# Splitting the weighted expert-row sum between the tensor engine and the vector engine for a range of rows

A Trainium2 kernel in raw Bass, reviewed for correctness before it was run.

## The reference

~~~python
import math
import jax, jax.numpy as jnp
from jax import lax
import numpy as np
D_MODEL = 1024
BATCH = 1
SEQ = 512
DEPTH = 1
DEC_BATCH = 1
DEC_SEQ = 32
PAST_LEN = 512
CHUNK = 64
CONV_W = 4
EPS = 1e-6
DN_HEADS = 8
DN_DK = 128
DN_DV = 128
DN_QK = DN_HEADS * DN_DK
DN_V = DN_HEADS * DN_DV
DN_CONV_CH = 2 * DN_QK + DN_V
LRU_WIDTH = D_MODEL
LRU_BLOCKS = 8
LRU_BDIM = LRU_WIDTH // LRU_BLOCKS
LRU_C = 8.0
PEER_HEADS = 8
PEER_NKEYS = 128
PEER_N = PEER_NKEYS * PEER_NKEYS
PEER_DK = 128
PEER_DKH = PEER_DK // 2
PEER_TOPK = 16
PEER_TOKEN_BLOCK = 128
IN_SPLITS = (DN_CONV_CH, DN_V, LRU_WIDTH, LRU_WIDTH, D_MODEL, D_MODEL, DN_HEADS, DN_HEADS)
IN_COLS = DN_CONV_CH + DN_V + 2 * LRU_WIDTH + 2 * D_MODEL + 2 * DN_HEADS
kernel_name = "hybrid_gdn_rglru_peer_stream_step"
def rmsnorm(x, g):
    xf = x.astype(jnp.float32)
    r = lax.rsqrt(jnp.mean(xf * xf, axis=-1, keepdims=True) + EPS)
    return (xf * r).astype(x.dtype) * g
def l2norm(x):
    return x * lax.rsqrt(jnp.sum(x * x, axis=-1, keepdims=True) + EPS)
def split_cols(t, sizes):
    offs = [int(o) for o in np.cumsum(sizes)[:-1]]
    return jnp.split(t, offs, axis=-1)
def causal_conv(x, buf, w, b=None):
    T = x.shape[1]
    xp = jnp.concatenate([buf.astype(x.dtype), x], axis=1)
    y = xp[:, 0:T] * w[0]
    for j in range(1, CONV_W):
        y = y + xp[:, j:j + T] * w[j]
    if b is not None:
        y = y + b
    return y, xp[:, -(CONV_W - 1):]
def gated_delta_rule(q, k, v, g, beta, S0):
    B, T, H, DK = q.shape
    L = min(CHUNK, T)
    assert T % L == 0
    nc = T // L
    def chunks(t):
        return t.reshape(B, nc, L, H, t.shape[-1]).transpose(1, 0, 3, 2, 4)
    qc, kc, vc = chunks(q), chunks(k), chunks(v)
    gc = g.reshape(B, nc, L, H).transpose(1, 0, 3, 2)
    bc = beta.reshape(B, nc, L, H).transpose(1, 0, 3, 2)
    G = jnp.cumsum(gc, axis=-1)
    incl = jnp.tril(jnp.ones((L, L), dtype=bool))
    strict = jnp.tril(jnp.ones((L, L), dtype=bool), -1)
    diff = G[..., :, None] - G[..., None, :]
    dec = jnp.where(incl, jnp.exp(jnp.where(incl, diff, 0.0)), 0.0)
    kk = jnp.einsum('cbhid,cbhjd->cbhij', kc, kc)
    A = jnp.where(strict, bc[..., :, None] * kk * dec, 0.0) + jnp.eye(L, dtype=q.dtype)
    gam = jnp.exp(G)
    rhs = jnp.concatenate([(bc * gam)[..., None] * kc, bc[..., None] * vc], axis=-1)
    sol = lax.linalg.triangular_solve(A, rhs, left_side=True, lower=True, unit_diagonal=True)
    Wm, Uv = sol[..., :DK], sol[..., DK:]
    QK = jnp.einsum('cbhid,cbhjd->cbhij', qc, kc) * dec
    qg = qc * gam[..., None]
    kend = kc * jnp.exp(G[..., -1:] - G)[..., None]
    gend = gam[..., -1]
    def step(S, inp):
        Wc, Uvc, QKc, qgc, kendc, gendc = inp
        U = Uvc - jnp.einsum('bhlk,bhkv->bhlv', Wc, S)
        o = jnp.einsum('bhlk,bhkv->bhlv', qgc, S) + jnp.einsum('bhij,bhjv->bhiv', QKc, U)
        S = gendc[..., None, None] * S + jnp.einsum('bhlk,bhlv->bhkv', kendc, U)
        return S, o
    S, o = lax.scan(step, S0, (Wm, Uv, QK, qg, kend, gend))
    o = o.transpose(1, 0, 3, 2, 4).reshape(B, T, H, vc.shape[-1])
    return o, S
def rg_lru(x, h0, w_r, b_r, w_i, b_i, lam):
    B, T, _ = x.shape
    xb = x.reshape(B, T, LRU_BLOCKS, LRU_BDIM)
    r = jax.nn.sigmoid(jnp.einsum('btnd,nde->btne', xb, w_r) + b_r).reshape(B, T, LRU_WIDTH)
    i = jax.nn.sigmoid(jnp.einsum('btnd,nde->btne', xb, w_i) + b_i).reshape(B, T, LRU_WIDTH)
    log_a = -LRU_C * r * jax.nn.softplus(-lam)
    a = jnp.exp(log_a)
    bterm = jnp.sqrt(-jnp.expm1(2.0 * log_a)) * (i * x)
    def comb(lhs, rhs):
        a1, b1 = lhs
        a2, b2 = rhs
        return a1 * a2, a2 * b1 + b2
    Acum, Bcum = lax.associative_scan(comb, (a, bterm), axis=1)
    h = Acum * h0[:, None, :] + Bcum
    return h, h[:, -1]
def peer(n, w_q, keys, u_tab, v_tab):
    B, T, D = n.shape
    N = B * T
    nb = -(-N // PEER_TOKEN_BLOCK)
    flat = jnp.pad(n.reshape(N, D), ((0, nb * PEER_TOKEN_BLOCK - N), (0, 0)))
    flat = flat.reshape(nb, PEER_TOKEN_BLOCK, D)
    def block(xb):
        m = xb.shape[0]
        q = (xb @ w_q).reshape(m, PEER_HEADS, 2, PEER_DKH)
        s = jnp.einsum('nhpc,hpkc->nhpk', q, keys).astype(jnp.float32)
        s1, i1 = lax.top_k(s[:, :, 0], PEER_TOPK)
        s2, i2 = lax.top_k(s[:, :, 1], PEER_TOPK)
        cand = (s1[..., :, None] + s2[..., None, :]).reshape(m, PEER_HEADS, PEER_TOPK * PEER_TOPK)
        top, pos = lax.top_k(cand, PEER_TOPK)
        e = (jnp.take_along_axis(i1, pos // PEER_TOPK, axis=-1) * PEER_NKEYS
             + jnp.take_along_axis(i2, pos % PEER_TOPK, axis=-1))
        gate = jax.nn.softmax(top, axis=-1).astype(xb.dtype)
        e = e.reshape(m, PEER_HEADS * PEER_TOPK)
        gate = gate.reshape(m, PEER_HEADS * PEER_TOPK)
        u = jnp.take(u_tab, e, axis=0)
        act = jax.nn.gelu(jnp.einsum('nkd,nd->nk', u, xb), approximate=False) * gate
        vv = jnp.take(v_tab, e, axis=0)
        return jnp.einsum('nk,nkd->nd', act, vv)
    out = lax.map(block, flat).reshape(nb * PEER_TOKEN_BLOCK, D)[:N]
    return out.reshape(B, T, D)
def layer(x, S0, dn_buf0, h0, lru_buf0, w_in, dn_conv_w, dn_a_log, dn_dt_bias, dn_norm_g,
          lru_conv_w, lru_conv_b, lru_w_r, lru_b_r, lru_w_i, lru_b_i, lru_lambda,
          w_branch_a, w_branch_b, w_out, ln1_g, ln2_g, peer_w_q, peer_keys, peer_u, peer_v):
    f32 = jnp.float32
    B, T, _ = x.shape
    n = rmsnorm(x, ln1_g)
    proj = n @ w_in
    qkv, z, lx, ly, ga, gb, bt, dc = split_cols(proj, IN_SPLITS)
    qkv_c, dn_buf = causal_conv(qkv, dn_buf0, dn_conv_w)
    qkv_c = jax.nn.silu(qkv_c).astype(f32)
    q, k, v = jnp.split(qkv_c, [DN_QK, 2 * DN_QK], axis=-1)
    q = l2norm(q.reshape(B, T, DN_HEADS, DN_DK)) * (DN_DK ** -0.5)
    k = l2norm(k.reshape(B, T, DN_HEADS, DN_DK))
    v = v.reshape(B, T, DN_HEADS, DN_DV)
    beta = jax.nn.sigmoid(bt.astype(f32))
    g = -jnp.exp(dn_a_log.astype(f32)) * jax.nn.softplus(dc.astype(f32) + dn_dt_bias.astype(f32))
    o, S = gated_delta_rule(q, k, v, g, beta, S0.astype(f32))
    o = rmsnorm(o, dn_norm_g.astype(f32)) * jax.nn.silu(z.astype(f32).reshape(B, T, DN_HEADS, DN_DV))
    o_a = o.reshape(B, T, DN_V).astype(x.dtype)
    lc, lru_buf = causal_conv(lx, lru_buf0, lru_conv_w, lru_conv_b)
    h, hT = rg_lru(lc.astype(f32), h0.astype(f32), lru_w_r.astype(f32), lru_b_r.astype(f32),
                   lru_w_i.astype(f32), lru_b_i.astype(f32), lru_lambda.astype(f32))
    o_b = h.astype(x.dtype) * jax.nn.gelu(ly)
    mix = jax.nn.sigmoid(ga) * (o_a @ w_branch_a) + jax.nn.sigmoid(gb) * (o_b @ w_branch_b)
    x = x + mix @ w_out
    x = x + peer(rmsnorm(x, ln2_g), peer_w_q, peer_keys, peer_u, peer_v)
    return x, S.astype(x.dtype), dn_buf, hT.astype(x.dtype), lru_buf
def setup_inputs(seed: int = 0) -> dict:
    key = jax.random.key(seed)
    ks = jax.random.split(key, 32)
    f32 = jnp.float32
    def nrm(k, shape, s):
        return jax.random.normal(k, shape, f32) * s
    a0 = jax.random.uniform(ks[17], (DEPTH, LRU_WIDTH), f32, 0.9, 0.999) ** (1.0 / LRU_C)
    dt = jnp.exp(jax.random.uniform(ks[9], (DEPTH, DN_HEADS), f32, math.log(1e-3), math.log(1e-1)))
    return {
        'x_prompt': nrm(ks[0], (BATCH, SEQ, D_MODEL), 1.0),
        'x_sample': nrm(ks[1], (DEC_BATCH, DEC_SEQ, D_MODEL), 1.0),
        'state_dn': nrm(ks[2], (DEPTH, DEC_BATCH, DN_HEADS, DN_DK, DN_DV), 0.1),
        'state_dn_conv': nrm(ks[3], (DEPTH, DEC_BATCH, CONV_W - 1, DN_CONV_CH), 1.0),
        'state_lru_h': nrm(ks[4], (DEPTH, DEC_BATCH, LRU_WIDTH), 0.5),
        'state_lru_conv': nrm(ks[5], (DEPTH, DEC_BATCH, CONV_W - 1, LRU_WIDTH), 1.0),
        'w_in': nrm(ks[6], (DEPTH, D_MODEL, IN_COLS), D_MODEL ** -0.5),
        'dn_conv_w': nrm(ks[7], (DEPTH, CONV_W, DN_CONV_CH), CONV_W ** -0.5),
        'dn_a_log': jnp.log(jax.random.uniform(ks[8], (DEPTH, DN_HEADS), f32, 1.0, 16.0)),
        'dn_dt_bias': dt + jnp.log(-jnp.expm1(-dt)),
        'dn_norm_g': 1.0 + nrm(ks[10], (DEPTH, DN_DV), 0.02),
        'lru_conv_w': nrm(ks[11], (DEPTH, CONV_W, LRU_WIDTH), CONV_W ** -0.5),
        'lru_conv_b': nrm(ks[12], (DEPTH, LRU_WIDTH), 0.02),
        'lru_w_r': nrm(ks[13], (DEPTH, LRU_BLOCKS, LRU_BDIM, LRU_BDIM), LRU_BDIM ** -0.5),
        'lru_b_r': nrm(ks[14], (DEPTH, LRU_BLOCKS, LRU_BDIM), 0.02),
        'lru_w_i': nrm(ks[15], (DEPTH, LRU_BLOCKS, LRU_BDIM, LRU_BDIM), LRU_BDIM ** -0.5),
        'lru_b_i': nrm(ks[16], (DEPTH, LRU_BLOCKS, LRU_BDIM), 0.02),
        'lru_lambda': jnp.log(a0) - jnp.log1p(-a0),
        'w_branch_a': nrm(ks[18], (DEPTH, DN_V, D_MODEL), DN_V ** -0.5),
        'w_branch_b': nrm(ks[19], (DEPTH, LRU_WIDTH, D_MODEL), LRU_WIDTH ** -0.5),
        'w_out': nrm(ks[20], (DEPTH, D_MODEL, D_MODEL), D_MODEL ** -0.5),
        'ln1_g': 1.0 + nrm(ks[21], (DEPTH, D_MODEL), 0.02),
        'ln2_g': 1.0 + nrm(ks[22], (DEPTH, D_MODEL), 0.02),
        'peer_w_q': nrm(ks[23], (DEPTH, D_MODEL, PEER_HEADS * PEER_DK), D_MODEL ** -0.5),
        'peer_keys': nrm(ks[24], (DEPTH, PEER_HEADS, 2, PEER_NKEYS, PEER_DKH), PEER_DKH ** -0.5),
        'peer_u': nrm(ks[25], (DEPTH, PEER_N, D_MODEL), D_MODEL ** -0.5),
        'peer_v': nrm(ks[26], (DEPTH, PEER_N, D_MODEL), 0.5),
        'final_g': 1.0 + nrm(ks[27], (D_MODEL,), 0.02),
    }
def reference(x_prompt, x_sample, state_dn, state_dn_conv, state_lru_h, state_lru_conv,
              w_in, dn_conv_w, dn_a_log, dn_dt_bias, dn_norm_g, lru_conv_w, lru_conv_b,
              lru_w_r, lru_b_r, lru_w_i, lru_b_i, lru_lambda, w_branch_a, w_branch_b, w_out,
              ln1_g, ln2_g, peer_w_q, peer_keys, peer_u, peer_v, final_g):
    bp = x_prompt.shape[0]
    dt = x_prompt.dtype
    xp, xs = x_prompt, x_sample
    dn_p, dnc_p, lh_p, lc_p = [], [], [], []
    dn_s, dnc_s, lh_s, lc_s = [], [], [], []
    for l in range(DEPTH):
        params = (w_in[l], dn_conv_w[l], dn_a_log[l], dn_dt_bias[l], dn_norm_g[l],
                  lru_conv_w[l], lru_conv_b[l], lru_w_r[l], lru_b_r[l], lru_w_i[l], lru_b_i[l],
                  lru_lambda[l], w_branch_a[l], w_branch_b[l], w_out[l], ln1_g[l], ln2_g[l],
                  peer_w_q[l], peer_keys[l], peer_u[l], peer_v[l])
        xp, S, db, hT, lb = layer(
            xp,
            jnp.zeros((bp, DN_HEADS, DN_DK, DN_DV), dt),
            jnp.zeros((bp, CONV_W - 1, DN_CONV_CH), dt),
            jnp.zeros((bp, LRU_WIDTH), dt),
            jnp.zeros((bp, CONV_W - 1, LRU_WIDTH), dt),
            *params)
        dn_p.append(S); dnc_p.append(db); lh_p.append(hT); lc_p.append(lb)
        xs, S, db, hT, lb = layer(xs, state_dn[l], state_dn_conv[l], state_lru_h[l], state_lru_conv[l], *params)
        dn_s.append(S); dnc_s.append(db); lh_s.append(hT); lc_s.append(lb)
    y_prompt = rmsnorm(xp, final_g)
    y_sample = rmsnorm(xs, final_g)
    new_dn_p = jnp.stack(dn_p)
    new_dn_conv_p = jnp.stack(dnc_p)
    new_lru_h_p = jnp.stack(lh_p)
    new_lru_conv_p = jnp.stack(lc_p)
    new_dn_s = jnp.stack(dn_s)
    new_dn_conv_s = jnp.stack(dnc_s)
    new_lru_h_s = jnp.stack(lh_s)
    new_lru_conv_s = jnp.stack(lc_s)
    return (y_prompt, y_sample, new_dn_p, new_dn_conv_p, new_lru_h_p, new_lru_conv_p,
            new_dn_s, new_dn_conv_s, new_lru_h_s, new_lru_conv_s)
_drawn_inputs = setup_inputs
def setup_inputs(seed=0):
    import zlib
    import numpy as np
    out = dict(_drawn_inputs(seed))
    spreads = {}
    factors = {'lru_b_r': 8.0, 'lru_b_i': 5.976, 'final_g': 3.104}
    for name, (base, spread) in spreads.items():
        noise = np.random.default_rng([zlib.crc32(name.encode()), seed]).standard_normal(out[name].shape)
        drawn = base * np.exp(spread * noise) if base else spread * noise
        out[name] = __import__('jax').numpy.asarray(drawn.astype(out[name].dtype))
    for name, factor in factors.items():
        out[name] = (out[name] * factor).astype(out[name].dtype)
    return out
~~~

## The kernel before

This version passed the check below.

Parts that the change does not touch are left out, as marked.

~~~python
from contextlib import ExitStack
import concourse.bass as bass
import numpy as np
from concourse import mybir
F32 = mybir.dt.float32
F32R = mybir.dt.float32r
I32 = mybir.dt.int32
U32 = mybir.dt.uint32
ALU = mybir.AluOpType
ACT = mybir.ActivationFunctionType
AX_X = mybir.AxisListType.X
ds = bass.ds
P = 128
D = 1024
KC = D // P
TP, TS = 512, 32
NT = TP + TS
HALF = NT // 2
NTILE = TP // P
H = 8
CW = 4
HIST = CW - 1
# ... lines 23 to 27 left out
EPS = 1e-6
LRU_C = 8.0
NKEYS = 128
TOPK = 16
LEVELS = 7
RING = 4
SLOTS = 8
NEG = -3.0e38
QUARTERS = P // TS
SPREAD = H // QUARTERS
GROUP_CHUNKS = {"lx": KC, "ly": KC, "ga": KC, "gb": KC, "branch_b": KC, "z": KC, "qkv": 3 * KC}
N_STREAM = sum(GROUP_CHUNKS.values())
def trunk_program(nc, a, o):
    ctx = ExitStack()
    with ctx:
        def sb(name, shape, dt=F32):
            return ctx.enter_context(nc.sbuf_tensor(name, shape, dt))
        def sem(name):
            return ctx.enter_context(nc.semaphore(name))
# ... lines 47 to 80 left out
        def rounded(name, at, *dims):
            with ExitStack() as before:
                if at:
                    before.enter_context(nc.sbuf_tensor(f"before_{name}", [P, at], F32))
                return before.enter_context(nc.sbuf_tensor(name, [P, *dims], F32R))
        RINGS = 8704
        TD = RINGS + 7 * 2 * D
        STATE = 34816
        TAIL = 39168
        WHI = TAIL + RING * KC * P
# ... lines 91 to 105 left out
        LRU = T0 + 6 * D
# ... lines 107 to 139 left out
        NB = KC * (P + TS)
        mix_b, n2t_b, q_b = ([view(j * NB, KC, n) for n in (P, P, P, P + TS)] for j in range(3))
        W2 = KC * N2
        NG = view(0, KC, NP2)
        LC, LA = view(KC * NP2, KC, N2), view(KC * NP2 + W2, KC, N2)
        o3 = KC * NP2 + 2 * W2
        VB = view(o3, KC // 2, N2)
# ... lines 147 to 151 left out
        LI, LT = view(TD + 3 * D, KC, N2), view(TD + 3 * D + W2, KC, N2)
# ... lines 153 to 163 left out
        NDIAG = len(diag)
# ... lines 165 to 181 left out
        ps = ctx.enter_context(nc.psum_tensor("ps", [P, 8, 512], F32))
# ... lines 183 to 293 left out
        x2_ready = sem("x2_ready")
        n2_sq = sem("n2_sq")
        n2_root = sem("n2_root")
        n2_rcp = sem("n2_rcp")
        n2_ready = sem("n2_ready")
        n2_tr = sem("n2_tr")
        n2_copied = sem("n2_copied")
        pick_step = sem("pick_step")
        shift_ready = sem("shift_ready")
        gate_exp = sem("gate_exp")
        idx_ready = sem("idx_ready")
        gate_ready = sem("gate_ready")
        slot_free = sem("slot_free")
        row_in = [sem(f"row_in{s}") for s in range(SLOTS)]
        dot_ready = sem("dot_ready")
        gelu_ready = sem("gelu_ready")
        diag_ready = sem("diag_ready")
        share_ready = sem("share_ready")
        packed = sem("packed")
        qsp_zero = sem("qsp_zero")
        fin_step = sem("fin_step")
        fin_copy = sem("fin_copy")
        fin_sq = sem("fin_sq")
        fin_root = sem("fin_root")
        y_ready = sem("y_ready")
        y_out = sem("y_out")
        small_out = sem("small_out")
        block = ctx.enter_context(nc.Block())
        PARAMS = [(ident, "ident"), (upper, "upper"), (lvl, "lvl"), (fold, "fold"),
                  (iota16, "iota16"), (dn_w, "dn_conv_w"), (lru_w, "lru_conv_w"),
                  (lru_b, "lru_conv_b"), (b_r, "lru_b_r"), (b_i, "lru_b_i"), (lam, "lru_lambda"),
                  (h0, "state_lru_h"), (dn_hist, "state_dn_conv"), (lru_hist, "state_lru_conv"),
                  (dn_g, "dn_norm_g"), (w_ba, "w_ba")]
        N_PARAMS = 16 * (len(PARAMS) + 4)
        SHIFT = 2 * KC
        starts = np.cumsum([0] + list(GROUP_CHUNKS.values())).tolist()
        CH_LX, CH_LY, CH_GA, CH_GB, CH_BB, CH_Z, CH_QKV, CH_BA = starts
        PR_GATE = CH_GA
        PR_GA, PR_GB, PR_BB, PR_Z, PR_QKV, PR_BA = (c + SHIFT for c in starts[2:])
        N_LX = KC
        CONVS = N_LX + 3 * KC
        NPAIR = TOPK // 2
        PICK_AT = (1, 4, 7)
        LAG = 1
        NS = (NTILE * H + SPREAD) * TOPK
        VLAG = 3
        NPICK = NTILE * H + SPREAD
        PICKS = 19
        PICK_HALVES = 5
        NCH = 3 * KC + 2
        CH_WOUT, CH_G2, CH_WQ, CH_KEYS = KC, 2 * KC, 2 * KC + 1, 3 * KC + 1
        def rows(t):
            return TS if isinstance(t, int) and t == NTILE else P
        def uses(k):
            return k * 16
        HG = H // 2
        GROUPS = [(g, slice(g * HG, (g + 1) * HG)) for g in range(2)]
# ... lines 351 to 356 left out
        def wait_apart(eng, sem_, value, constant):
            if not isinstance(value, int):
                value = eng.compute_val(value)
            eng.wait_ge(constant, 1)
            eng.wait_ge(sem_, value)
        def chain(eng, sem_, base, constant=None):
            n = [0]
            def link(ins):
                n[0] += 1
                ins.then_inc(sem_, 1)
                if constant is not None:
                    wait_apart(eng, sem_, base + n[0], constant)
                else:
                    eng.wait_ge(sem_, base + n[0])
            return link, n
        def act_of(t, j):
            m = td[min(t, 3)][:, j * KC:(j + 1) * KC, :]
            return m[:, :, P:P + TS] if t == NTILE else m[:, :, 0:P]
        def unit_of(u, j):
# ... lines 376 to 388 left out
        def used_after(c):
            return sum(src not in ("g2", "gate") for src, _, _ in feed[:c + 1])
        def chunk_done(u, i):
            return used_after(chunk_at(u, i))
        def group_done(i):
            return used_after(group_at(i))
        def landed(c):
            return uses(N_STREAM // RING + c // RING + 1)
        def freed(p):
            if p < KC:
                return conv_ready, CONVS + p + 1
            if p < 3 * KC:
                return g_gate, p - KC + 1
            if p < 6 * KC:
                return g_evac, p - 3 * KC + 1
            if p < 8 * KC:
                n, bb = divmod(p - 6 * KC, 2)
                return (g_bb, n + 1) if bb else (g_evac, 3 * KC + n + 1)
            return conv_ready, CONVS + p - 7 * KC + 1
        def group_bank(p):
            return 2 + p % 6
        def bank_heads(g, j, L):
            return ps[0:L, 2 + 3 * g + j, :].rearrange("p (h i) -> p h i", h=HG)
        PA, PB, PC = range(3)
        def levels(t):
            return (rows(t) - 1).bit_length()
        def solved(t):
            return 11 + 4 * (levels(t) - 1)
        NG2 = 9 * KC + 2
        BD, BT, feed = [], [], []
        stages = 0
        for u in range(NTILE):
            if u == 2:
                BG = stages
                stages += 87
                feed += [("stream", CH_LX + n, BG + n) for n in range(KC)]
                feed += [("gate", j, BG + 17) for j in range(2)]
                for first, at in ((CH_GA, 18), (CH_Z, 26), (CH_LY, 34)):
# ... lines 427 to 440 left out
        FIRST = BD[1]
        PACE = [(1, 104, BD[1], BG), (104, 200, BG, BD[2]), (200, 239, BD[2], BD[3]), (239, 367, BD[3], stages)]
# ... lines 443 to 458 left out
        def trunk(delta, tail, second):
# ... lines 460 to 464 left out
            return Weave(parts)
        def ends(kk):
            if kk >= NS:
                return NTILE, kk - NS
            return kk // P - 1, kk % P if kk >= P else -1
        @block.sync
        def _(sp):
# ... lines 472 to 480 left out
            for dst, name in ((alog, "dn_a_log"), (dtb, "dn_dt_bias")):
                sp.dma_start(dst[:], a[name].broadcast_to([P, H])).then_inc(params_in, 16)
            sp.dma_start(state[False][:], a["state_dn"]).then_inc(state_in, 16)
            sp.wait_ge(n_ready, KC)
            sp.dma_start(a["spill_n"], n_t[:, :, N1:NT]).then_inc(n_spilled, 16)
# ... lines 486 to 520 left out
            def loads():
# ... lines 522 to 533 left out
                for s in range(3):
                    sp.wait_ge(stg_out[s], uses(2 * KC))
                sp.dma_start(td[3][:, 3 * KC:6 * KC, :], a["spill3"][:, 3 * KC:6 * KC, :]).then_inc(qkv_in, 16)
                yield BT[2] + 10
# ... lines 538 to 542 left out
                sp.dma_start(o["dn_p"], state[True][:, :, :]).then_inc(dn_out, 16)
                sp.dma_start(o["dn_s"], state[False][:, :, :]).then_inc(dn_out, 16)
            def put(q, row):
                sp.dma_start(a["spill3"][:, row, :], stg[q % 3]).then_inc(stg_out[q % 3], 16)
# ... lines 547 to 566 left out
            for kk in range(NS):
# ... lines 568 to 572 left out
                if kk == 3 * P + 1:
                    sp.wait_ge(n2_ready, norms(3))
                    sp.wait_ge(dot_ready, 3 * P // 2)
                    for q in range(QUARTERS):
                        sp.dma_start(n2p[q * TS:(q + 1) * TS, :], n2s[0:TS, :]).then_inc(packed, 16)
            sp.wait_ge(y_out, uses(NTILE + 1))
            sp.wait_ge(small_out, uses(2))
            sp.wait_ge(dn_out, uses(2))
        @block.tensor
        def _(pe):
# ... lines 583 to 632 left out
            def delta(t, g, b):
                L, NL, E = rows(t), levels(t), solved(t)
                hs = GROUPS[g][1]
                S = state[L == P]
# ... lines 637 to 741 left out
            def tail(u, b):
                N = width(u)
# ... lines 744 to 811 left out
            def second_sums():
# ... lines 813 to 822 left out
                for n in range(KC):
                    yield BG + n
                    if n == 0:
                        pe.wait_ge(sc_copied, 2)
                        pe.wait_ge(ng_in, uses(2))
                        pe.wait_ge(ng_zero, 1)
                    product(n, n, NG, NP2)
# ... lines 830 to 847 left out
                        pe.wait_ge(g_b, KC)
                    product(6 * KC + 2 * n + 1, 4 * KC + 3 + 2 * n, LI, N2)
                for m in range(3 * KC):
                    yield BG + 60 + m
                    product(8 * KC + m, 6 * KC + 2 + m, NG, NP2)
            def second_lru():
                yield stages
            def open_sum(t):
                L = rows(t)
                src = x2s if t == NTILE else x2
                if t:
                    pe.wait_ge(fin_sq, t)
                for half in range(2):
                    mm = pe.matmul(ps[0:L, half, :], ident[0:L, 0:L], src[0:L, half * 512:(half + 1) * 512],
                                   start=True, stop=False)
                mm.then_inc(x2_taken, 1)
            def add_row(k):
                L = rows(k // P)
                pe.wait_ge(diag_ready, k + 1)
                for half in range(2):
                    mm = pe.matmul(ps[0:L, half, :], diag[k % NDIAG][:, 0:L],
                                   ring[k % SLOTS][:, D + half * 512:D + (half + 1) * 512],
                                   start=False, stop=k % P == P - 1 or k == NS - 1)
                mm.then_inc(slot_free, 1)
            flow = trunk(delta, tail, (second_sums(), second_lru()))
            flow.to(FIRST)
            for kk in range(NS + VLAG):
                flow.to(stage_at(kk))
                k = kk - VLAG
                if k >= 0:
                    if k % P == 0:
                        open_sum(k // P)
                    add_row(k)
        @block.scalar
        def _(act):
            def evac(j, pr, s, held):
                act.wait_ge(prod_ready, pr + 1)
                if held:
                    act.wait_ge(conv_ready, j - 1)
                act.copy(xpad[s % 2][:, HIST:HIST + N1], ps[:, s, 0:N1]).then_inc(pad_ready, 1)
                act.copy(hist1[:, ds(j, 1), :].rearrange("p o n -> p (o n)"), ps[:, s, N1 - HIST:N1]
                         ).then_inc(prod_used, 1)
            def row(m, c):
                return m[:, ds(c, 1), :].rearrange("p o n -> p (o n)")
            for c in range(KC):
                act.wait_ge(x_in[c], 16)
                act.activation(sq_x[:, c, :], x_t[:, c, :], ACT.Square).then_inc(sq_done, 1)
            act.wait_ge(ssq_done, 1)
            act.wait_ge(bg_zero, 1)
            act.activation(rstd1.rearrange("p (b n) -> p b n", b=2), both(0), ACT.Sqrt, scale=1.0 / D,
                           bias=eps_col[:, 0:1]).then_inc(root_done, 1)
            def split(c, quad=None):
                more, slot = divmod(c, RING)
                act.wait_ge(chunk_in[slot], uses(more + 1) if quad is None else uses(quad + (more + 1)))
                act.copy(w_hi[c % 2][:, :, :], wring[slot]).then_inc(hi_ready, 1)
            for c in range(KC):
                act.wait_ge(n_ready, c + 1)
                act.copy(n_hi[:, c, :], n_t[:, c, 0:N1]).then_inc(n_hi_ready, 1)
            split(0)
            split(1)
            act.wait_ge(sp_x, 1)
            act.activation(spl[:, :], spx[:, :], ACT.Abs).then_inc(sp_abs, 1)
            act.wait_ge(sp_abs, 1)
            act.activation(spl[:, :], spl[:, :], ACT.Exp, scale=-1.0).then_inc(sp_abs, 1)
            act.activation(alog[:, :], alog[:, :], ACT.Exp)
            act.wait_ge(sp_abs, 2)
            act.activation(spl[:, :], spl[:, :], ACT.Ln, bias=1.0).then_inc(sp_log, 1)
            act.activation(beta[:, :, :], bg[:, :, 0:H], ACT.Sigmoid).then_inc(sp_log, 1)
            def conv_group(first, last, ch0, pr0, split_last, silu):
# ... lines 917 to 921 left out
                def quad(i, first_quad, splits):
                    for s in range(RING):
                        j = i * RING + s
                        evac(j, j + (pr0 - first), s, first > 0 or not first_quad or s > 1)
                        if s < splits:
                            split(s + 2, i + (ch0 - first) // RING)
# ... lines 928 to 961 left out
            for n in range(KC):
                act.activation(row(lru_th, n), row(lru_a, n), ACT.Tanh, scale=cn[:, ds(n, 1)]).then_inc(lru_tanh, 1)
            for n in range(KC):
                act.wait_ge(lru_tanh, n + 1)
                act.activation(row(lru_a, n), row(lru_a, n), ACT.Exp, scale=cn[:, ds(n, 1)]).then_inc(lru_exp, 1)
            act.wait_ge(n_spilled, 16)
            group(CH_GA, through(0, ACT.Sigmoid))
            for n in range(KC):
                act.wait_ge(lru_one, n + 1)
                act.activation(row(lru_th, n), row(lru_th, n), ACT.Sqrt, scale=-1.0).then_inc(lru_root, 1)
            group(CH_GB, through(1, ACT.Sigmoid))
            group(CH_BB, lambda n, slot: None)
# ... lines 974 to 979 left out
            def delta(t, g, b):
                L, NL, E = rows(t), levels(t), solved(t)
# ... lines 982 to 989 left out
                elif t == 2:
                    act.wait_ge(conv_used, 6 * KC)
                    for s in range(3):
                        act.wait_ge(stg_out[s], uses(2 * KC))
                elif t == 3:
                    act.wait_ge(qkv_in, 16)
                elif t == NTILE:
                    act.wait_ge(d_os, nth(t - 1, g))
                act.activation(sq_q[:, hs, 0:L], q[:, hs, :], ACT.Square)
                act.activation(sq_k[:, hs, 0:L], k[:, hs, :], ACT.Square).then_inc(d_sq, 1)
                yield b + 1
                act.wait_ge(d_bc, nth(t, g))
# ... lines 1002 to 1019 left out
                for lv in range(1, NL):
                    yield b + 9 + 4 * lv
                    act.wait_ge(d_p, nth_level(t, lv, g))
                    act.copy(pmat[0:L, hs, 0:L], bank(PB)[:, :, 0:L]).then_inc(d_pc, 1)
                yield b + E + 3
                act.wait_ge(d_u, nth(t, g))
                act.activation(umat[0:L, hs, :], bank(PA), ACT.Identity, scale=-1.0).then_inc(d_uc, 1)
                yield b + E + 5
                act.wait_ge(d_os, nth(t, g))
# ... lines 1029 to 1040 left out
            def tail(u, b):
                N = width(u)
# ... lines 1043 to 1085 left out
            def second_sums():
                def halo(j, p, c):
# ... lines 1088 to 1092 left out
                    old = lru_hist[:, j, :] if j < KC else dn_hist[:, j - KC, :]
                    act.copy(x[:, HIST + N1:SMP0], old).then_inc(pad_ready, 1)
                def through(j, n, q, p, c, func):
                    act.wait_ge(tw_used, group_done(c))
                    if q >= 3:
                        act.wait_ge(stg_out[q % 3], uses(q // 3))
                    x = ps[:, group_bank(p), :]
                    act.activation(td[2][:, j * KC + n, :], x[:, HIST:HIST + P], func)
# ... lines 1101 to 1133 left out
                def silu(m):
                    q = 3 * KC + m
                    act.wait_ge(conv_ready, CONVS + KC + m + 1)
                    act.wait_ge(stg_out[q % 3], uses(q // 3))
                    y = yc[m % 2]
                    act.activation(td[2][:, q, :], y[:, 0:P], ACT.Silu)
# ... lines 1140 to 1147 left out
            def second_lru():
                yield BG + 20
                act.wait_ge(g_gate, 2 * KC)
                for half in range(2):
                    if half:
                        yield BG + 21
                    for n in range(4 * half, 4 * half + 4):
                        ins = act.activation(LT[:, n, :], LA[:, n, :], ACT.Tanh, scale=cn[:, n:n + 1])
                    ins.then_inc(g_tanh, 1)
                for half in range(2):
                    yield BG + 22 + half
                    act.wait_ge(g_tanh, half + 1)
                    for n in range(4 * half, 4 * half + 4):
                        ins = act.activation(LA[:, n, :], LA[:, n, :], ACT.Exp, scale=cn[:, n:n + 1])
                    ins.then_inc(g_exp, 1)
                for half in range(2):
                    yield BG + 26 + half
                    act.wait_ge(g_one, half + 1)
                    m = LT[:, 4 * half:4 * half + 4, :]
                    act.activation(m, m, ACT.Sqrt, scale=-1.0).then_inc(g_root, 1)
            def pick_gates(n):
                act.wait_ge(shift_ready, n + 1)
                act.activation(gexp[:, :], gexp[:, :], ACT.Exp).then_inc(gate_exp, 1)
            def finish_sums(t):
                L = rows(t)
                act.wait_ge(slot_free, min((t + 1) * P, NS))
                if t:
                    act.wait_ge(y_out, uses(t))
                acc = ps[0:L, 0:2, :].rearrange("p b n -> p (b n)")
                act.copy(fin[0:L, :], acc).then_inc(fin_copy, 1)
                act.wait_ge(fin_copy, t + 1)
                act.activation(acc, acc, ACT.Square, accum_out=ssum[0:L, 0:1]).then_inc(fin_sq, 1)
            def finish_root(t):
                L = rows(t)
                act.wait_ge(fin_sq, t + 1)
                act.activation(ssum[0:L, 1:2], ssum[0:L, 0:1], ACT.Sqrt, scale=1.0 / D,
                               bias=eps_col[0:L, 0:1]).then_inc(fin_root, 1)
            def store(t):
                act.wait_ge(y_ready, t + 1)
                act.dma_start(o["y"][t * P:t * P + rows(t), :], fin[0:rows(t), :]).then_inc(y_out, 16)
            def diag_pair(u):
                L = rows(2 * u // P)
                eye = ident[:, :] if L == P else fold[:, :]
                act.wait_ge(share_ready, u + 1)
                for k in (2 * u, 2 * u + 1):
                    if k >= NDIAG:
                        act.wait_ge(slot_free, k - NDIAG + 1)
                    act.activation(diag[k % NDIAG][:, 0:L], eye, ACT.Identity, scale=share[u % 4][:, k % 2:k % 2 + 1]
                                   ).then_inc(diag_ready, 1)
            flow = trunk(delta, tail, (second_sums(), second_lru()))
            flow.to(FIRST)
            for n in range(LAG):
                pick_gates(n)
            for kk in range(NS + VLAG + 6):
                t, k = ends(kk)
                if k == VLAG:
                    finish_sums(t)
                if kk % 2 and kk < NS:
                    u = kk // 2
                    act.wait_ge(dot_ready, u + 1)
                    act.activation(gelu_d[u % 4][:, :], dots[u % 4][:, :], ACT.Gelu).then_inc(gelu_ready, 1)
                if kk % 2 and 0 < kk // 2 <= NS // 2:
                    diag_pair(kk // 2 - 1)
                flow.to(stage_at(kk))
                n = kk // TOPK + LAG
                if n < NPICK and kk % TOPK == PICK_AT[1] + 1:
                    pick_gates(n)
                if k == VLAG + 1:
                    finish_root(t)
                if k == VLAG + 3:
                    store(t)
        @block.gpsimd
        def _(pool):
            def lower(first, last):
                with pool.Fori(first // RING, last // RING) as i:
                    for s in range(RING):
                        pool.wait_ge(hi_ready, i * RING + (s + 1))
                        pool.tensor_tensor(w_lo[s][:, :, :], wring[s], w_hi[s % 2][:, :, :].bitcast(F32), ALU.subtract
                                           ).then_inc(lo_ready, 1)
            for c in range(KC):
                pool.wait_ge(n_hi_ready, c + 1)
                pool.tensor_tensor(n_lo[:, c, :], n_t[:, c, 0:N1], n_hi[:, c, :].bitcast(F32), ALU.subtract
                                   ).then_inc(n_lo_ready, 1)
            lower(0, CH_BA)
            pool.wait_ge(lru_done, 1)
            pool.memset(state[True][:, :, :], 0.0).then_inc(state_zero, 1)
            for kk in range(NS):
                if kk % TOPK == 0:
                    pool.wait_ge(idx_ready, kk // TOPK + 1)
                if kk >= SLOTS:
                    pool.wait_ge(slot_free, kk - SLOTS + 1)
                pool.indirect_dma_start(
                    out=ring[kk % SLOTS], out_offset=None, in_=a["uv"],
                    in_offset=bass.IndirectOffsetOnAxis(ap=idx[:, kk:kk + 1], axis=0),
                ).then_inc(row_in[kk % SLOTS], 16)
        @block.vector
        def _(dve):
            def row(m, c):
                return m[:, ds(c, 1), :].rearrange("p o n -> p (o n)")
            dve.memset(ones[:, :], 1.0).then_inc(ones_ready, 1)
            dve.memset(bg[:, :, :], 0.0)
            for s in range(2):
                dve.memset(xpad[s][:, 0:HIST], 0.0)
            dve.memset(eps_col[:, :], EPS).then_inc(bg_zero, 1)
            dve.wait_ge(root_done, 1)
            dve.wait_ge(ln_in, 16)
            dve.reciprocal(rstd1, rstd1).then_inc(rstd_done, 1)
            dve.wait_ge(rstd_done, 1)
            for c in range(KC):
# ... lines 1257 to 1263 left out
            dve.wait_ge(bg_ready, 1)
            dve.tensor_scalar(spx[:, 0:KC], lam[:, :], -1.0, None, ALU.mult)
            dve.tensor_tensor(spx[:, KC:].rearrange("p (t h) -> p t h", h=H), bg[:, :, H:2 * H],
                              dtb[:, :].unsqueeze(1).broadcast_to([P, NTILE + 1, H]), ALU.add).then_inc(sp_x, 1)
            dve.wait_ge(sp_log, 2)
            dve.scalar_tensor_tensor(out=spx[:, :], in0=spx[:, :], scalar=0.0, in1=spl[:, :],
                                     op0=ALU.max, op1=ALU.add).then_inc(sp_sum, 1)
            dve.wait_ge(sp_sum, 1)
            dve.tensor_scalar(cn[:, :], spx[:, 0:KC], -LRU_C, None, ALU.mult)
            dve.scalar_tensor_tensor(out=glog[:, :].rearrange("p (t h) -> p t h", h=H),
                                     in0=spx[:, KC:].rearrange("p (t h) -> p t h", h=H), scalar=-1.0,
                                     in1=alog[:, :].unsqueeze(1).broadcast_to([P, NTILE + 1, H]),
                                     op0=ALU.mult, op1=ALU.mult).then_inc(g_ready, 1)
            def conv(j, w, s, held, bias=None, dst=None):
                dve.wait_ge(pad_ready, j + 1)
                if held:
                    dve.wait_ge(conv_used, j - (N_LX + 1))
                x, y = xpad[s], ycv[s]
                if bias is None:
                    ins = dve.tensor_scalar(y, x[:, 0:N1], w[:, 0:1], None, ALU.mult)
                else:
                    ins = dve.tensor_scalar(y, x[:, 0:N1], w[:, 0:1], bias, ALU.mult, ALU.add)
# ... lines 1286 to 1296 left out
            with dve.Fori(0, KC // 2) as i:
                for s in range(2):
# ... lines 1299 to 1302 left out
                    dve.scalar_tensor_tensor(out=row(lru_th, n), in0=lru_v[s], scalar=1.0, in1=row(lru_th, n),
                                             op0=ALU.add, op1=ALU.mult).then_inc(lru_one, 1)
            with dve.Fori(0, KC) as n:
                A, I = row(lru_a, n), row(lru_i, n)
# ... lines 1307 to 1340 left out
            def delta(t, g, b):
                L, NL, E = rows(t), levels(t), solved(t)
                hs = GROUPS[g][1]
                z, q, k = (act_of(t, j) for j in (2, 3, 4))
                S = state[L == P]
# ... lines 1346 to 1385 left out
                dve.wait_ge(d_p, nth_level(t, 0, g))
                dve.tensor_tensor(tinv[0:L, hs, 0:L], eye, bank(PB)[:, :, 0:L], ALU.subtract).then_inc(d_t, 1)
                dve.wait_ge(d_t, nth_level(t, 0, g))
                blocks(1)
# ... lines 1390 to 1423 left out
            def tail(u, b):
                N = width(u)
# ... lines 1426 to 1440 left out
                dve.wait_ge(tw_used, chunk_done(u, CH_G2 - 1))
                dve.wait_ge(xt_in, uses(u + 1))
                dve.tensor_tensor(x2, ps[:, 5:7, :].rearrange("p b n -> p (b n)"), x2, ALU.add).then_inc(x2_ready, 1)
                if u == 3:
                    dve.wait_ge(xs_in, 16)
                    dve.tensor_tensor(x2s[0:TS, :], ps[0:TS, 2:4, :].rearrange("p b n -> p (b n)"), x2s[0:TS, :],
                                      ALU.add).then_inc(x2_ready, 1)
                yield b + 19
                dve.wait_ge(n2_root, u + 1)
# ... lines 1450 to 1464 left out
            def second_sums():
# ... lines 1466 to 1502 left out
                for n in range(KC):
# ... lines 1504 to 1506 left out
                    dve.wait_ge(g_evac, 3 * KC + n + 1)
                    dve.wait_ge(stg_out[q % 3], uses(q // 3))
                    x, gate_b = ps[:, group_bank(6 * KC + 2 * n + 1), :], sg[n % 2]
                    dve.tensor_tensor(td[2][:, KC + n, :], x[:, 0:P], gate_b[:, 0:P], ALU.mult)
# ... lines 1511 to 1514 left out
            def second_lru():
# ... lines 1516 to 1518 left out
                for half in range(2):
# ... lines 1520 to 1525 left out
                    dve.scalar_tensor_tensor(out=half_of(LT, half), in0=flat, scalar=1.0, in1=half_of(LT, half),
                                             op0=ALU.add, op1=ALU.mult).then_inc(g_one, 1)
                    if half == 0:
                        dve.wait_ge(g_one, 1)
# ... lines 1530 to 1535 left out
                for n in range(KC):
# ... lines 1537 to 1540 left out
                    dve.tensor_tensor_scan(LA[:, n, N1:N2], LA[:, n, N1:N2], LI[:, n, N1:N2], h0[:, n:n + 1],
                                           ALU.mult, ALU.add).then_inc(g_scan, 1)
                yield BG + 34
                dve.wait_ge(g_scan, KC)
# ... lines 1545 to 1561 left out
            def pick_halves(n):
                t, h = divmod(n, H)
                link, made = chain(dve, pick_step, n * PICKS)
                dve.wait_ge(sc_copied, min(t + 1, NTILE))
                src = scores_sb[:, :, h, :] if t < NTILE else scores_s[:, :, h, :]
                top16(src, 2, v16, i16, link)
                dve.tensor_copy(i16f[:, :, :], i16[:, :, :])
                link(dve.tensor_tensor(cand[:, 0, :].rearrange("p (a b) -> p a b", a=TOPK),
                                       v16[:, 0, :].unsqueeze(2).broadcast_to([P, TOPK, TOPK]),
                                       v16[:, 1, :].unsqueeze(1).broadcast_to([P, TOPK, TOPK]), ALU.add))
                assert made[0] == PICK_HALVES
                return made[0]
            def pick_top(n, done):
                link, made = chain(dve, pick_step, n * PICKS + done)
                top16(cand, 1, top, pos, link)
                dve.tensor_scalar(gexp[:, :], top[:, 0, :], top[:, 0, 0:1], None, ALU.subtract
                                  ).then_inc(shift_ready, 1)
                return done + made[0]
            def pick_experts(n, done):
                link, made = chain(dve, pick_step, n * PICKS + done)
                dve.tensor_scalar(posu[:, 0, :], pos[:, 0, :], 4, None, ALU.logical_shift_right)
                link(dve.tensor_scalar(posu[:, 1, :], pos[:, 0, :], 15, None, ALU.bitwise_and))
                link(dve.tensor_copy(posf[:, :, :], posu[:, :, :]))
                for p in range(2):
# ... lines 1586 to 1588 left out
                    link(dve.tensor_tensor(hot[:, :, :], hot[:, :, :],
                                           i16f[:, p, :].unsqueeze(1).broadcast_to([P, TOPK, TOPK]), ALU.mult))
                    link(dve.tensor_reduce(e12[:, p, :], hot[:, :, :], AX_X, ALU.add))
                dve.scalar_tensor_tensor(out=idx[:, n * TOPK:(n + 1) * TOPK], in0=e12[:, 0, :],
                                         scalar=float(NKEYS), in1=e12[:, 1, :], op0=ALU.mult, op1=ALU.add
                                         ).then_inc(idx_ready, 1)
                dve.wait_ge(gate_exp, n + 1)
                link(dve.tensor_reduce(gsum[:, 0:1], gexp[:, :], AX_X, ALU.add))
                link(dve.reciprocal(gsum[:, 1:2], gsum[:, 0:1]))
                dve.tensor_scalar(gate[:, n * TOPK:(n + 1) * TOPK], gexp[:, :], gsum[:, 1:2], None,
                                  ALU.mult).then_inc(gate_ready, 1)
                assert done + made[0] == PICKS, made
                return 0
            def dot(k):
                t, s = k // P, k % SLOTS
                if k == NTILE * P:
                    dve.wait_ge(packed, uses(QUARTERS))
                dve.wait_ge(row_in[s], uses(k // SLOTS + 1))
                ins = dve.tensor_tensor_reduce(ring[s][:, 0:D], ring[s][:, 0:D], n2p if t == NTILE else n2[t % 2],
                                               1.0, 0.0, ALU.mult, ALU.add, dots[k // 2 % 4][:, k % 2:k % 2 + 1])
                if k % 2:
                    ins.then_inc(dot_ready, 1)
            def share_pair(u):
                if u % (TOPK // 2) == 0:
                    dve.wait_ge(gate_ready, 2 * u // TOPK + 1)
                dve.wait_ge(gelu_ready, u + 1)
                dve.tensor_tensor(share[u % 4][:, :], gelu_d[u % 4][:, :], gate[:, 2 * u:2 * u + 2], ALU.mult
                                  ).then_inc(share_ready, 1)
            def finish(t):
                L = rows(t)
                dve.wait_ge(fin_root, t + 1)
                dve.reciprocal(ssum[0:L, 2:3], ssum[0:L, 1:2]).then_inc(fin_step, 1)
                dve.wait_ge(fin_step, t + 1)
                dve.wait_ge(gf_in, 16)
                dve.scalar_tensor_tensor(out=fin[0:L, :], in0=fin[0:L, :], scalar=ssum[0:L, 2:3],
                                         in1=gf[0:L, :], op0=ALU.mult, op1=ALU.mult).then_inc(y_ready, 1)
            flow = trunk(delta, tail, (second_sums(), second_lru()))
            flow.to(FIRST)
            for n in range(LAG):
                pick_experts(n, pick_top(n, pick_halves(n)))
            made = 0
            for kk in range(NS + VLAG + 6):
                if kk < NS:
                    dot(kk)
                if kk % 2 and 0 < kk // 2 <= NS // 2:
                    share_pair(kk // 2 - 1)
                flow.to(stage_at(kk))
                n = kk // TOPK + LAG
                if n < NPICK and kk % TOPK == PICK_AT[0]:
                    made = pick_halves(n)
                if n < NPICK and kk % TOPK == PICK_AT[1]:
                    made = pick_top(n, made)
                if n < NPICK and kk % TOPK == PICK_AT[2]:
                    made = pick_experts(n, made)
                t, k = ends(kk)
                if k == VLAG + 2:
                    finish(t)
def _chunks(w):
    k, n = w.shape
    return np.ascontiguousarray(w.reshape(k // P, P, n // P, P).transpose(2, 1, 0, 3))
def _features(v):
    v = v.reshape(*v.shape[:-1], v.shape[-1] // P, P)
    return np.ascontiguousarray(np.moveaxis(np.moveaxis(v, -1, 0), -1, 1))
def _constants():
    i = np.arange(P)
    upper = (i[None, :] >= i[:, None]).astype(np.float32)
    lvl = np.zeros((P, LEVELS, P), np.float32)
    for lv in range(LEVELS):
        s = 1 << lv
        same = (i[:, None] // (2 * s)) == (i[None, :] // (2 * s))
        lvl[:, lv, :] = same & ((i[:, None] // s) % 2 == 0) & ((i[None, :] // s) % 2 == 1)
    return {
        "ident": np.eye(P, dtype=np.float32), "upper": upper, "lvl": lvl,
        "fold": (i[:, None] % TS == np.arange(TS)[None, :]).astype(np.float32),
        "iota16": np.broadcast_to(np.arange(TOPK, dtype=np.float32), (P, TOPK)).copy(),
    }
_OUTS = {"y": (NT, D), "tails": (P, 4 * KC, 2 * HIST), "lru_last": (P, KC, 2), "dn_p": (P, H, P),
         "dn_s": (P, H, P)}
_SPILL = {"spill_n": (P, KC, N2), "spill3": (P, 6 * KC, P + TS)}
def kernel(**inputs):
# ... lines 1669 to 1703 left out
    a = {k: nc.dram_tensor(f"in_{k}", x.shape, mybir.dt.from_np(x.dtype), kind="ExternalInput").ap()
         for k, x in arrays.items()}
    o = {k: nc.dram_tensor(f"out_{k}", s, F32, kind="ExternalOutput").ap() for k, s in _OUTS.items()}
    a.update({k: nc.dram_tensor(k, s, F32, kind="Internal").ap() for k, s in _SPILL.items()})
# ... lines 1708 to 1721 left out
~~~

## The change

While the interleaved trunk stages keep the tensor engine busy (rows 104 to 238), every odd expert row is taken off it. The vector engine scales that row by its share and accumulates it in `fin` instead of using a diagonal matmul into PSUM. For tiles with such rows, a `join` adds the PSUM partial sum to `fin` before the norm. Diagonal buffers, `slot_free` and ring-slot release are renumbered by `on_pe`, and a new semaphore `row_added` counts the vector engine's rows.

~~~diff
--- before.py
+++ after.py
@@ -308,8 +308,9 @@
         dot_ready = sem("dot_ready")
         gelu_ready = sem("gelu_ready")
         diag_ready = sem("diag_ready")
         share_ready = sem("share_ready")
+        row_added = sem("row_added")
         packed = sem("packed")
         qsp_zero = sem("qsp_zero")
         fin_step = sem("fin_step")
         fin_copy = sem("fin_copy")
@@ -404,8 +405,14 @@
             if p < 8 * KC:
                 n, bb = divmod(p - 6 * KC, 2)
                 return (g_bb, n + 1) if bb else (g_evac, 3 * KC + n + 1)
             return conv_ready, CONVS + p - 7 * KC + 1
+        def on_dve(k):
+            return 104 <= k < 239 and k % 2 == 1
+        def on_pe(k):
+            return sum(not on_dve(j) for j in range(k))
+        def mixed(t):
+            return any(on_dve(k) for k in range(t * P, min((t + 1) * P, NS)))
         def group_bank(p):
             return 2 + p % 6
         def bank_heads(g, j, L):
             return ps[0:L, 2 + 3 * g + j, :].rearrange("p (h i) -> p h i", h=HG)
@@ -862,13 +869,13 @@
                                    start=True, stop=False)
                 mm.then_inc(x2_taken, 1)
             def add_row(k):
                 L = rows(k // P)
-                pe.wait_ge(diag_ready, k + 1)
+                pe.wait_ge(diag_ready, on_pe(k) + 1)
                 for half in range(2):
-                    mm = pe.matmul(ps[0:L, half, :], diag[k % NDIAG][:, 0:L],
+                    mm = pe.matmul(ps[0:L, half, :], diag[on_pe(k) % NDIAG][:, 0:L],
                                    ring[k % SLOTS][:, D + half * 512:D + (half + 1) * 512],
-                                   start=False, stop=k % P == P - 1 or k == NS - 1)
+                                   start=False, stop=on_pe(k + 1) == on_pe(min((k // P + 1) * P, NS)))
                 mm.then_inc(slot_free, 1)
             flow = trunk(delta, tail, (second_sums(), second_lru()))
             flow.to(FIRST)
             for kk in range(NS + VLAG):
@@ -876,9 +883,10 @@
                 k = kk - VLAG
                 if k >= 0:
                     if k % P == 0:
                         open_sum(k // P)
-                    add_row(k)
+                    if not on_dve(k):
+                        add_row(k)
         @block.scalar
         def _(act):
             def evac(j, pr, s, held):
                 act.wait_ge(prod_ready, pr + 1)
@@ -1169,15 +1177,16 @@
                 act.wait_ge(shift_ready, n + 1)
                 act.activation(gexp[:, :], gexp[:, :], ACT.Exp).then_inc(gate_exp, 1)
             def finish_sums(t):
                 L = rows(t)
-                act.wait_ge(slot_free, min((t + 1) * P, NS))
-                if t:
-                    act.wait_ge(y_out, uses(t))
                 acc = ps[0:L, 0:2, :].rearrange("p b n -> p (b n)")
-                act.copy(fin[0:L, :], acc).then_inc(fin_copy, 1)
+                if not mixed(t):
+                    act.wait_ge(slot_free, on_pe(min((t + 1) * P, NS)))
+                    if t:
+                        act.wait_ge(y_out, uses(t))
+                    act.copy(fin[0:L, :], acc).then_inc(fin_copy, 1)
                 act.wait_ge(fin_copy, t + 1)
-                act.activation(acc, acc, ACT.Square, accum_out=ssum[0:L, 0:1]).then_inc(fin_sq, 1)
+                act.activation(acc, fin[0:L, :], ACT.Square, accum_out=ssum[0:L, 0:1]).then_inc(fin_sq, 1)
             def finish_root(t):
                 L = rows(t)
                 act.wait_ge(fin_sq, t + 1)
                 act.activation(ssum[0:L, 1:2], ssum[0:L, 0:1], ACT.Sqrt, scale=1.0 / D,
@@ -1189,11 +1198,14 @@
                 L = rows(2 * u // P)
                 eye = ident[:, :] if L == P else fold[:, :]
                 act.wait_ge(share_ready, u + 1)
                 for k in (2 * u, 2 * u + 1):
-                    if k >= NDIAG:
-                        act.wait_ge(slot_free, k - NDIAG + 1)
-                    act.activation(diag[k % NDIAG][:, 0:L], eye, ACT.Identity, scale=share[u % 4][:, k % 2:k % 2 + 1]
+                    if on_dve(k):
+                        continue
+                    n = on_pe(k)
+                    if n >= NDIAG:
+                        act.wait_ge(slot_free, n - NDIAG + 1)
+                    act.activation(diag[n % NDIAG][:, 0:L], eye, ACT.Identity, scale=share[u % 4][:, k % 2:k % 2 + 1]
                                    ).then_inc(diag_ready, 1)
             flow = trunk(delta, tail, (second_sums(), second_lru()))
             flow.to(FIRST)
             for n in range(LAG):
@@ -1234,9 +1246,13 @@
             for kk in range(NS):
                 if kk % TOPK == 0:
                     pool.wait_ge(idx_ready, kk // TOPK + 1)
                 if kk >= SLOTS:
-                    pool.wait_ge(slot_free, kk - SLOTS + 1)
+                    k = kk - SLOTS
+                    if on_dve(k):
+                        pool.wait_ge(row_added, k + 1 - on_pe(k + 1))
+                    else:
+                        pool.wait_ge(slot_free, on_pe(k + 1))
                 pool.indirect_dma_start(
                     out=ring[kk % SLOTS], out_offset=None, in_=a["uv"],
                     in_offset=bass.IndirectOffsetOnAxis(ap=idx[:, kk:kk + 1], axis=0),
                 ).then_inc(row_in[kk % SLOTS], 16)
@@ -1613,8 +1629,25 @@
                     dve.wait_ge(gate_ready, 2 * u // TOPK + 1)
                 dve.wait_ge(gelu_ready, u + 1)
                 dve.tensor_tensor(share[u % 4][:, :], gelu_d[u % 4][:, :], gate[:, 2 * u:2 * u + 2], ALU.mult
                                   ).then_inc(share_ready, 1)
+            def add_row(k):
+                t = k // P
+                v, w = ring[k % SLOTS][:, D:2 * D], share[k // 2 % 4][:, k % 2:k % 2 + 1]
+                dve.wait_ge(share_ready, k // 2 + 1)
+                if on_pe(k) - on_pe(t * P) == k - t * P:
+                    if t:
+                        dve.wait_ge(y_out, uses(t))
+                    dve.tensor_scalar(fin, v, w, None, ALU.mult).then_inc(row_added, 1)
+                else:
+                    dve.wait_ge(row_added, k - on_pe(k))
+                    dve.scalar_tensor_tensor(out=fin, in0=v, scalar=w, in1=fin, op0=ALU.mult, op1=ALU.add
+                                             ).then_inc(row_added, 1)
+            def join(t):
+                k = (t + 1) * P
+                dve.wait_ge(slot_free, on_pe(k))
+                dve.wait_ge(row_added, k - on_pe(k))
+                dve.tensor_tensor(fin, ps[:, 0:2, :].rearrange("p b n -> p (b n)"), fin, ALU.add).then_inc(fin_copy, 1)
             def finish(t):
                 L = rows(t)
                 dve.wait_ge(fin_root, t + 1)
                 dve.reciprocal(ssum[0:L, 2:3], ssum[0:L, 1:2]).then_inc(fin_step, 1)
@@ -1627,12 +1660,18 @@
             for n in range(LAG):
                 pick_experts(n, pick_top(n, pick_halves(n)))
             made = 0
             for kk in range(NS + VLAG + 6):
+                t, k = ends(kk)
+                if k == VLAG and mixed(t):
+                    join(t)
                 if kk < NS:
                     dot(kk)
                 if kk % 2 and 0 < kk // 2 <= NS // 2:
                     share_pair(kk // 2 - 1)
+                    for k in (kk - 3, kk - 2):
+                        if on_dve(k):
+                            add_row(k)
                 flow.to(stage_at(kk))
                 n = kk // TOPK + LAG
                 if n < NPICK and kk % TOPK == PICK_AT[0]:
                     made = pick_halves(n)
~~~

## The check

The check is the build for the chip, then a run in the instruction-level simulator with its race detector on. The run must end, and the outputs must be finite and agree with the reference within bounds. The ways it can end:

A. it passes
B. a data race: two accesses to the same memory (SBUF, PSUM or DRAM) that nothing orders, a PSUM bank conflict among them
C. a semaphore race: a wait that different increments can meet, or an increment or clear that is not ordered with a wait and can change what the wait sees
D. deadlock or hang: instructions wait on each other for ever, whether the build finds the cycle, the simulator stops, or the run times out
E. NaN or inf turns up in an output or on the way
F. wrong values: finite, but they differ from the reference by more than the check allows
G. a read of memory that was never written or still holds another tile's data, or an access out of bounds
H. the build refuses the kernel: no space, an operand or instruction that the hardware rules do not allow, or a check of the builder such as low-precision accumulation
I. the chip stops the program with an error

## The review, before the run

Sizes: NS = (4·8 + 2)·16 = 544. `on_dve` picks the odd rows 105 to 237. Tile 0 gives 12 rows to DVE (105 to 127) and tile 1 gives 55 (129 to 237), so `mixed` holds for tiles 0 and 1 only.

**`fin` across the boundary of tiles 0 and 1 (least trusted).** `fin` is one buffer. It holds tile 0's sum, then the normalised output, and is stored by ACT. Tile 1's first DVE row overwrites it, guarded in `add_row` by `dve.wait_ge(y_out, uses(t))`.

- That first row is k = 129. `on_pe(129) - on_pe(128)` = 1 = 129 − 128, so the first-row branch is taken and DVE waits for `y_out` >= 16.
- The DVE loop calls `add_row(kk - 2)` on odd kk, so `add_row(129)` is issued at kk = 131, after `join(0)`, `dot(131)` and `share_pair(64)`.
- `y_out` is raised only by `store(0)` on ACT, which needs `act.wait_ge(y_ready, t + 1)`.
- `y_ready` is raised only by `finish(0)` on DVE, under `if k == VLAG + 2`. `ends(133)` = (0, 5), so this is kk = 133.

DVE executes its stream in order. It stops at kk = 131 on a wait that its own work at kk = 133 must enable.

No other increment can meet the wait. The closing `sp.wait_ge(y_out, uses(NTILE + 1))` counts exactly five stores of 16. The other engines then stop too:

- ACT completes `finish_sums(0)` and `finish_root(0)`. At kk = 133 it waits for `dot_ready` >= 67, which needs `dot(133)`.
- PE waits for row 130's diagonal, which ACT builds after that gelu.
- Pool at kk = 137 waits for `row_added` >= 13, which stands at 12.

The old code had no such cycle, because ACT waited for `y_out` in `finish_sums`, a whole tile after the previous store.

**Other places checked:**

- `join(0)` at kk = 131 waits for `slot_free` >= 116 and `row_added` >= 12. Row 126, the last PE row, is issued at PE step 129. Row 127 is added by DVE at kk = 129. Both waits can be met.
- PSUM banks 0 and 1: `join` reads after all PE rows, and ACT's Square writes `acc` after `fin_copy`. `open_sum(1)` waits for `fin_sq` >= 1. All are ordered.
- Diagonal ring: `diag_pair` and PE's `add_row` both index by `on_pe(k)`. The reuse wait `n - NDIAG + 1` counts PE rows, as `slot_free` now does.
- Ring slots: Pool waits for `row_added` at `k + 1 - on_pe(k + 1)` on DVE rows and for `slot_free` at `on_pe(k + 1)` on PE rows. The dot on that row precedes both through gelu and share.
- `share`: DVE waits for `share_ready` before using the scalar. The buffer's next write is four pairs later, behind `share_pair`'s wait on `gelu_ready`, which orders ACT's reader and, through the `dot_ready` that the gelu waits for, DVE's own.
- `fin` read-modify-write: each accumulation waits for the previous `row_added`, so a same-engine read after write has the semaphore that the Trainium skill's VectorE page asks for.
- `stop` falls on the last PE row of each tile (126, 254, 383, 511 and 543).
- The inner `for k in (kk - 3, kk - 2)` shadows `k`, but `t, k = ends(kk)` runs again before `finish`.
- Numerics: the same fp32 products are summed in another order. The first row writes `fin` without reading it, so there is no uninitialised read.
- Operands: `v` and `fin` are both in SBUF, and `join` has only one PSUM input, so the one-PSUM-input rule in the skill's PSUM page holds.

**Not visible:** where `fin` is placed. It is now first written at kk = 107 instead of 131, so an overlap with trunk scratch memory would be a race before the stall. Nothing shown suggests one.

Chances: A 2%, B 4%, C 1%, D 89%, E 0.5%, F 1%, G 1%, H 1%, I 0.5%.

Forecast: D.

## The result

The version deadlocked.

~~~text
DeadlockException: Deadlock detected!
simulate(): machine quiescent with 18 timeline(s) still parked — deadlock:
  core 0 I-10290: parked on SemWait { wait: SyncWait { sync_type: semaphore, id: 246, ant_name: Some("row_added"), wait_mode: sem_ge_imm, wait_value: Some(13), wait_reg: None }, receive_overhead_ns: 8 }
  core 0 I-13694: parked on SemWait { wait: SyncWait { sync_type: semaphore, id: 254, ant_name: Some("y_out"), wait_mode: sem_ge_imm, wait_value: Some(16), wait_reg: None }, receive_overhead_ns: 7 }
  core 0 I-13696: parked on DeviceAcquire { device: Engine { engine: DVE, component: WAIT_STAGE }, role: OTHER, parts: DeviceParts { mask: 65535, mode: 0 } }
  core 0 I-13697: parked on DeviceAcquire { device: Engine { engine: DVE, component: WAIT_STAGE }, role: OTHER, parts: DeviceParts { mask: 65535, mode: 0 } }
  core 0 I-13699: parked on DeviceAcquire { device: Engine { engine: DVE, component: WAIT_STAGE }, role: OTHER, parts: DeviceParts { mask: 65535, mode: 0 } }
  core 0 I-13701: parked on DeviceAcquire { device: Engine { engine: DVE, component: WAIT_STAGE }, role: OTHER, parts: DeviceParts { mask: 65535, mode: 0 } }
  core 0 I-3112: parked on DeviceAcquire { device: Engine { engine: PE, component: WAIT_STAGE }, role: OTHER, parts: DeviceParts { mask: 65535, mode: 0 } }
  core 0 I-3112: parked on SemWait { wait: SyncWait { sync_type: semaphore, id: 244, ant_name: Some("diag_ready"), wait_mode: sem_ge_imm, wait_value: Some(118), wait_reg: None }, receive_overhead_ns: 29 }
  core 0 I-3113: parked on DeviceAcquire { device: Engine { engine: PE, component: WAIT_STAGE }, role: OTHER, parts: DeviceParts { mask: 65535, mode: 0 } }
  core 0 I-3115: parked on DeviceAcquire { device: Engine { engine: PE, component: WAIT_STAGE }, role: OTHER, parts: DeviceParts { mask: 65535, mode: 0 } }
  core 0 I-400: parked on SemWait { wait: SyncWait { sync_type: semaphore, id: 203, ant_name: Some("g_evac"), wait_mode: sem_ge_imm, wait_value: Some(8), wait_reg: None }, receive_overhead_ns: 0 }
  core 0 I-7644: parked on SemWait { wait: SyncWait { sync_type: semaphore, id: 242, ant_name: Some("dot_ready"), wait_mode: sem_ge_imm, wait_value: Some(67), wait_reg: None }, receive_overhead_ns: 8 }
  core 0 I-7646: parked on DeviceAcquire { device: Engine { engine: Activation, component: WAIT_STAGE }, role: OTHER, parts: DeviceParts { mask: 65535, mode: 0 } }
  Core 0: ACT waits for DVE, DVE waits for ACT.
  The program has branches, so an instruction said to be still to come may never run.
[cut]
~~~

## The repair

A later version passed the same check. Against the failing version:

~~~diff
--- before.py
+++ after.py
@@ -401,19 +401,19 @@
             if p < 3 * KC:
                 return g_gate, p - KC + 1
             if p < 6 * KC:
                 return g_evac, p - 3 * KC + 1
             if p < 8 * KC:
                 n, bb = divmod(p - 6 * KC, 2)
                 return (g_bb, n + 1) if bb else (g_evac, 3 * KC + n + 1)
             return conv_ready, CONVS + p - 7 * KC + 1
         def on_dve(k):
-            return 104 <= k < 239 and k % 2 == 1
+            return 104 <= k < 239 and k % P > 10 and k % 2 == 1
         def on_pe(k):
             return sum(not on_dve(j) for j in range(k))
         def mixed(t):
             return any(on_dve(k) for k in range(t * P, min((t + 1) * P, NS)))
         def group_bank(p):
             return 2 + p % 6
         def bank_heads(g, j, L):
             return ps[0:L, 2 + 3 * g + j, :].rearrange("p (h i) -> p h i", h=HG)
         PA, PB, PC = range(3)
~~~

## Why

**The fault.** Tile 1's first vector-engine row waits for an event that the vector engine enables only later in its own stream. The lines are the new guard in the vector engine's `add_row`, `dve.wait_ge(y_out, uses(t))`, and the row choice `return 104 <= k < 239 and k % 2 == 1`, which allows a DVE row at the very start of a tile.

**Order on DVE.** Within one trip the code runs `join`, `dot`, `share_pair`, `add_row`, the trunk, the picks, then `finish`.
- At kk = 131 the inner loop covers rows 128 and 129. Row 129 is on DVE.
- The test `on_pe(k) - on_pe(t * P) == k - t * P` gives 117 − 116 = 1 on the left and 1 on the right. The first-row branch is taken, with a wait for `y_out` >= 16.
- `finish(0)` stands under `if k == VLAG + 2`, with k = 5, so at kk = 133, two trips later.

**Order on ACT.** The gelu of pair 66 comes at kk = 133, behind `act.wait_ge(dot_ready, u + 1)`. `store(0)` stands under `if k == VLAG + 3`, so at kk = 134. It also needs `y_ready` from `finish(0)`.

**Who waits for whom.** DVE at kk = 131 waits for `store(0)`, at ACT kk = 134. ACT at kk = 133 waits for `dot_ready` 67, raised by `dot(133)` at DVE kk = 133. Each lies behind the other's wait. Even if ACT could reach `store(0)`, it would wait for `finish(0)`, which also lies behind the parked DVE wait.

**The message.** Each value matches.
- `y_out` 16 is `uses(1)`. In the printed code only this DVE wait asks for 16 there: ACT's next is 32, at tile 2, and SP's is 80.
- `dot_ready` 67 is ACT at kk = 133.
- `diag_ready` 118 is row 130: `on_pe(130)` + 1 = 117 + 1. ACT builds that diagonal after the gelu it is stuck on.
- `row_added` 13 is Pool at kk = 137, releasing row 129's slot: 130 − 117. Tile 0 supplied 12.

PE and Pool are victims. The tool's summary names the cycle: "ACT waits for DVE, DVE waits for ACT."

**The repair.** The only changed line adds `k % P > 10` to `on_dve`. Tile 0's rows, 105 to 127, are unchanged. Tile 1's DVE rows now begin at 139, where 139 % 128 = 11, so 50 rows remain instead of 55. Row 139 is added at kk = 141, after `finish(0)` at DVE kk = 133. In the printed code, what ACT needs from DVE to reach and issue `store(0)` at kk = 134 lies in DVE trips up to 133; the trunk stages of trip 134, which ACT runs before the store, are only partly printed, but they too lie before DVE's trip 141. The first-row test still selects row 139, since `on_pe(139) - on_pe(128)` = 11.

This is a cure. The `y_out` wait stays and still keeps tile 1's sum from overwriting `fin` before its store. It has only moved behind the work that satisfies it. All other lines of the change, such as the `on_pe` renumbering, `join` and the `row_added` waits, are untouched in the version that passed.

**Not settled.** A smaller bound should also do. Row 131 would be issued at kk = 133, before `finish(0)` in that trip, and would still stall. Row 133, issued at kk = 135, should not, as far as the printed lines show. So `k % P > 4` should be enough, not run. SP's parked wait on `g_evac` 8 fits a stalled ACT, but the lines that raise `g_evac` are left out.

## On a chip

It would hang there too: the cycle is between semaphore waits in the code, and the Trainium skill's PSUM page says the ScalarE and VectorE queues are strict FIFO, so neither engine could reach its later instruction. No chip run is shown.

## The review in hindsight

The review was right. The deciding step was to place wait and enabler on the same in-order engine by trip number: "It stops at kk = 131 on a wait that its own work at kk = 133 must enable." It also predicted where ACT (67), Pool (13) and PE (row 130) would park. The tool printed 67 and 13, and `diag_ready` 118, which is row 130.

There is one real slip, without effect on the verdict. The review puts the `stop` rows at "126, 254, 383, 511 and 543". `on_dve` ends below 239, so row 255 belongs to PE, and tile 1's last PE row is 255. `on_pe(255)` is one less than `on_pe(256)`, so the flag falls on 255, as it should.

The review also left out that `store(0)` itself stands at ACT kk = 134, one trip behind ACT's parked wait. That closes the ACT–DVE cycle without `y_ready`. Its open worry about the earlier first write of `fin` at kk = 107 is answered by the later version, which keeps that first write and passed.

## What to carry to other kernels

When an accumulation moves from the end of a tile to its first rows, its output buffer is claimed much earlier, while the previous tile's result may still be waiting to be finished and stored. For each new reuse wait, write down the trip of the wait and the trip of every step that leads to its increment, on each engine, including the waiting engine's own later work. If any such step lies behind the wait in an in-order stream, move the first use past it and keep the wait.
